# A change to a kernel

A Trainium2 kernel in Tile for eight cores. Each change is traced through the code before it is run; then its result is given, and at the end why.

## The inputs

From the reference program:

~~~python
D_MODEL = 2048
BATCH = 1
SEQ = 256
DEPTH = 2
HEAD_DIM = 64
SGU_WIDTH = D_MODEL // 2
N_SGU_HEADS = SGU_WIDTH // HEAD_DIM
SGU_HEAD_DIM = SGU_WIDTH // N_SGU_HEADS
CHUNK = 128
ATTN_WIDTH = D_MODEL - SGU_WIDTH
N_Q_HEADS = ATTN_WIDTH // HEAD_DIM
N_KV_HEADS = 4
GROUP = N_Q_HEADS // N_KV_HEADS
WINDOW = 128
BLOCK = 128
NUM_BUCKETS = 32
MAX_DISTANCE = 128
IN_WIDTH = 2 * SGU_WIDTH + N_Q_HEADS * HEAD_DIM + 2 * N_KV_HEADS * HEAD_DIM
D_FF = -(-8 * D_MODEL // (3 * 256)) * 256
EPS = 1e-6
NEG_INF = -1e30
kernel_name = "hybrid_sgu_swa_sink_trunk"
_drawn_inputs = setup_float32
def setup_float32(seed: int = 0) -> dict:
    key = jax.random.key(0)
    ks = jax.random.split(key, 20)
    f32 = jnp.float32
    nrm = lambda k, shape, sc: jax.random.normal(k, shape, f32) * sc
    gain = lambda k, shape: 1.0 + 0.02 * jax.random.normal(k, shape, f32)
    return {
        "x": jax.random.normal(ks[0], (BATCH, SEQ, D_MODEL), f32),
        "rel_bias": nrm(ks[1], (NUM_BUCKETS, N_Q_HEADS), 0.1),
        "norm1_g": gain(ks[2], (DEPTH, D_MODEL)),
        "w_in": nrm(ks[3], (DEPTH, D_MODEL, IN_WIDTH), D_MODEL ** -0.5),
        "sgu_norm_g": gain(ks[4], (DEPTH, N_SGU_HEADS, SGU_HEAD_DIM)),
        "sgu_w": nrm(ks[5], (DEPTH, N_SGU_HEADS, CHUNK, CHUNK), CHUNK ** -0.5),
        "sgu_b": gain(ks[6], (DEPTH, N_SGU_HEADS, CHUNK)),
        "q_norm_g": gain(ks[7], (DEPTH, HEAD_DIM)),
        "k_norm_g": gain(ks[8], (DEPTH, HEAD_DIM)),
        "sinks": nrm(ks[9], (DEPTH, N_Q_HEADS), 0.5),
        "out_norm_a": gain(ks[10], (DEPTH, SGU_WIDTH)),
        "out_norm_b": gain(ks[11], (DEPTH, ATTN_WIDTH)),
        "w_out": nrm(ks[12], (DEPTH, D_MODEL, D_MODEL), D_MODEL ** -0.5),
        "norm2_g": gain(ks[13], (DEPTH, D_MODEL)),
        "w_gate": nrm(ks[14], (DEPTH, D_MODEL, D_FF), D_MODEL ** -0.5),
        "w_up": nrm(ks[15], (DEPTH, D_MODEL, D_FF), D_MODEL ** -0.5),
        "w_down": nrm(ks[16], (DEPTH, D_FF, D_MODEL), D_FF ** -0.5),
    }
def setup_float32(seed=0):
    import zlib
    import numpy as np
    out = dict(_drawn_inputs(seed))
    spreads = {}
    factors = {'sgu_norm_g': 7.437,
     'sgu_b': 4.959,
     'q_norm_g': 4.72,
     'k_norm_g': 4.646,
     'out_norm_a': 3.962,
     'out_norm_b': 3.755,
     'norm2_g': 3.852,
     'sinks': 5.55}
    for name, (base, spread) in spreads.items():
        noise = np.random.default_rng([zlib.crc32(name.encode()), seed]).standard_normal(out[name].shape)
        drawn = base * np.exp(spread * noise) if base else spread * noise
        out[name] = __import__('jax').numpy.asarray(drawn.astype(out[name].dtype))
    for name, factor in factors.items():
        out[name] = (out[name] * factor).astype(out[name].dtype)
    return out
def setup_inputs():
    return {k: jnp.asarray(v).astype(jnp.bfloat16) for k, v in setup_float32(0).items()}
~~~

## The kernel

This version passes the check below. Lines that stand in the diff are not repeated here, as marked.

~~~python
import math
import ml_dtypes
import numpy as np
import concourse.bass as bass
from concourse import mybir
BF = mybir.dt.bfloat16
F32 = mybir.dt.float32
F16 = mybir.dt.float16
I32 = mybir.dt.int32
ACT = mybir.ActivationFunctionType
ALU = mybir.AluOpType
AX = mybir.AxisListType
NCORE = 8
D = 2048
KC = 16
DEPTH = 2
FF = 704
FG = ((0, 384), (384, 320))
EPS = 1e-6
NEG = -1e30
GRP = [list(range(8))]
def input_shard_spec():
    ax = ("core_a", "core_b", "hbm")
    return {
        "rel_bias": (None, ax),
        "sgu_norm_g": (None, ax, None),
        "sgu_w": (None, ax, None, None),
        "sgu_b": (None, ax, None),
        "sinks": (None, ax),
        "out_norm_a": (None, ax),
        "out_norm_b": (None, ax),
        "w_out": (None, None, ax),
        "norm2_g": (None, ax),
        "w_gate": (None, None, ax),
        "w_up": (None, None, ax),
        "w_down": (None, ax, None),
    }
def _bucket(n):
    n = np.maximum(n, 0)
    nf = np.maximum(n, 1).astype(np.float32)
    large = 16 + (np.log(nf / np.float32(16)) / np.float32(math.log(8.0)) * np.float32(16)).astype(np.int32)
    return np.where(n < 16, n, np.minimum(large, 31))
def _onehot():
    oh = np.zeros((33, 384), np.float32)
    oh[32, :] = NEG
    for i in range(128, 256):
        oh[32, i] = 0.0
        oh[int(_bucket(np.array([255 - i]))[0]), i] = 1.0
    return oh.astype(ml_dtypes.bfloat16)
def kernel(tc, ins, outs):
    nc = tc.nc
    x_in, out = ins["x"], outs[0]
    bf = ml_dtypes.bfloat16
    c_ident = nc.inline_tensor(np.eye(128, dtype=np.float32).astype(bf), name="c_ident")
    c_anti = nc.inline_tensor(np.eye(128, dtype=np.float32)[::-1].copy().astype(bf), name="c_anti")
    c_mask = nc.inline_tensor(np.triu(np.ones((128, 128), np.float32)).astype(bf), name="c_mask")
    c_oh = nc.inline_tensor(_onehot(), name="c_oh")
    scr = nc.dram_tensor("rb_scr", [2, 384], BF)
    pid = nc.sync.partition_id()
    gpid = nc.gpsimd.partition_id()
    import contextlib
    with contextlib.ExitStack() as st:
        const = st.enter_context(tc.sbuf_pool(name="const", bufs=1))
        wp = st.enter_context(tc.sbuf_pool(name="wp", bufs=1))
        sb = st.enter_context(tc.sbuf_pool(name="sb", bufs=1))
        pz = st.enter_context(tc.psum_pool(name="pz", bufs=1))
        psc = st.enter_context(tc.psum_pool(name="psc", bufs=1))
        ptp = st.enter_context(tc.psum_pool(name="ptp", bufs=2))
        pde = st.enter_context(tc.psum_pool(name="pde", bufs=4))
        xin = []
        for b in range(2):
            xt = const.tile([128, D], BF, name=f"xin{b}")
            xin.append(xt)
        xres = [const.tile([128, 256], F32, name=f"xres{b}") for b in range(2)]
        xown = [const.tile([128, 256], BF, name=f"xown{b}") for b in range(2)]
        win = [wp.tile([128, KC, 512], BF, name=f"win{l}") for l in range(1)] * 2
        wo = [wp.tile([128, KC, 256], BF, name=f"wo{l}") for l in range(1)] * 2
        wg1 = wp.tile([128, KC, 320], BF, name="wg_1")
        wu1 = wp.tile([128, KC, 320], BF, name="wu_1")
        wg = [[wp.tile([128, KC, 384], BF, name=f"wg{l}_0"), wg1] for l in range(2)]
# ... lines 81 to 100 stand in the diff
                for q in range(4):
# ... lines 102 to 120 stand in the diff
        identh = const.tile([128, 128], F16, name="identh")
        nc.gpsimd.tensor_copy(identh[:], ident[:])
        rows = const.tile([34, 128], BF, name="rows")
        nc.scalar.dma_start(out=rows[0:16, :], in_=ins["norm1_g"][0].rearrange("(c p) -> c p", p=128))
        nc.gpsimd.dma_start(
            out=rows[16:18, :], in_=ins["norm1_g"][1, bass.ds(gpid * 256, 256)].rearrange("(c p) -> c p", p=128)
        )
        nc.gpsimd.dma_start(out=rows[18:22, :], in_=ins["norm2_g"][:, :].rearrange("l (c p) -> (l c) p", p=128))
        nc.gpsimd.dma_start(out=rows[22:24, :], in_=ins["out_norm_a"][:, :])
        nc.gpsimd.dma_start(out=rows[24:26, :], in_=ins["out_norm_b"][:, :])
        for h in range(2):
            nc.gpsimd.dma_start(out=rows[26:28, 64 * h : 64 * h + 64], in_=ins["q_norm_g"][:, :])
            nc.gpsimd.dma_start(out=rows[28:30, 64 * h : 64 * h + 64], in_=ins["k_norm_g"][:, :])
        nc.gpsimd.dma_start(out=rows[30:34, :], in_=ins["sgu_b"][:, :, :].rearrange("l h t -> (l h) t"))
        anti = const.tile([128, 128], BF, name="anti")
        nc.gpsimd.dma_start(out=anti[:], in_=c_anti[:, :])
        mask = const.tile([128, 128], BF, name="mask")
        nc.gpsimd.dma_start(out=mask[:], in_=c_mask[:, :])
        oh = const.tile([33, 384], BF, name="oh")
        nc.scalar.dma_start(out=oh[:], in_=c_oh[:, :])
        relb = const.tile([33, 2], BF, name="relb")
        nc.vector.memset(relb[:], 1.0)
        nc.scalar.dma_start(out=relb[0:32, :], in_=ins["rel_bias"][:, :])
        sw = const.tile([128, 4, 128], BF, name="sw")
        nc.gpsimd.dma_start(out=sw[:], in_=ins["sgu_w"][:, :, :, :].rearrange("l h t s -> t (l h) s"))
        gs = const.tile([128, 4, 64], BF, name="gs")
        nc.gpsimd.dma_start(
            out=gs[:].rearrange("p a d -> p (a d)"),
            in_=ins["sgu_norm_g"][:, :, :].rearrange("l h d -> (l h d)").unsqueeze(0).to_broadcast([128, 256]),
        )
        snk = const.tile([128, 4], BF, name="snk")
        nc.gpsimd.dma_start(
            out=snk[:], in_=ins["sinks"][:, :].rearrange("l h -> (l h)").unsqueeze(0).to_broadcast([128, 4])
        )
        G = const.tile([128, 34], F32, name="G")
        pg = ptp.tile([128, 34], BF, name="pg", tag="tp")
        nc.tensor.transpose(pg[:], rows[:], ident[0:34, 0:34])
        nc.vector.tensor_copy(G[:], pg[:])
        SQD = math.sqrt(float(D))
        nc.vector.tensor_scalar(out=G[:, 0:22], in0=G[:, 0:22], scalar1=SQD, scalar2=None, op0=ALU.mult)
        nc.vector.tensor_scalar(out=G[:, 22:26], in0=G[:, 22:26], scalar1=32.0, scalar2=None, op0=ALU.mult)
        nc.vector.tensor_scalar(out=G[:, 28:30], in0=G[:, 28:30], scalar1=8.0, scalar2=None, op0=ALU.mult)
        gs8 = const.tile([128, 4, 64], F32, name="gs8")
        nc.gpsimd.tensor_scalar(out=gs8[:], in0=gs[:], scalar1=8.0, scalar2=None, op0=ALU.mult)
        nsnk = const.tile([128, 4], F32, name="nsnk")
        nc.vector.tensor_scalar(out=nsnk[:], in0=snk[:], scalar1=-1.0, scalar2=None, op0=ALU.mult)
        prb = ptp.tile([2, 384], F32, name="prb", tag="tp")
        nc.tensor.matmul(prb[:], lhsT=relb[:], rhs=oh[:], start=True, stop=True)
        rbs = const.tile([2, 384], BF, name="rbs")
        nc.vector.tensor_copy(rbs[:], prb[:])
        nc.scalar.dma_start(out=scr[:, :], in_=rbs[:])
        T = const.tile([128, 2, 256], BF, name="T")
        nc.scalar.dma_start(out=T[:], in_=bass.AP(scr, 0, [[1, 128], [384, 2], [1, 256]]))
        wT = const.tile([128, 4, 128], BF, name="wT")
        for i in range(4):
            pw = ptp.tile([128, 128], BF, name="pw", tag="tp")
            nc.tensor.transpose(pw[:], sw[:, i, :], ident[:])
            nc.vector.tensor_tensor(out=wT[:, i, :], in0=pw[:], in1=mask[:], op=ALU.mult)
        qTz = [const.tile([128, 2, 128], F16, name=f"qTz{b}") for b in range(2)]
        hbuf = [const.tile([128, 768], BF, name=f"h{b}") for b in range(2)]
        for b in range(2):
            nc.gpsimd.memset(qTz[b][:], 0.0)
            nc.gpsimd.memset(hbuf[b][:, 704:768], 0.0)
        mixs = [const.tile([128, 260], BF, name=f"mixs{b}") for b in range(2)]
        xs = [const.tile([128, 258], F16, name=f"xs{b}") for b in range(2)]
        part = xin
        rA = [const.tile([128, NCORE, 260], BF, name=f"rA{b}") for b in range(2)]
        rD = [const.tile([128, NCORE, 256], BF, name=f"rD{b}") for b in range(2)]
        rX = [const.tile([128, NCORE, 258], F16, name=f"rX{b}") for b in range(2)]
        fin = [const.tile([128, 256], BF, name=f"fin{b}") for b in range(2)]
        xT0 = [const.tile([128, KC, 128], F16, name=f"xT0_{b}") for b in range(2)]
        rF = [t[:].bitcast(BF).rearrange("p c t -> p (c t)").rearrange("p (r f) -> p r f", r=NCORE) for t in xT0]
        kT = [const.tile([128, 256], F16, name=f"kT{l}") for l in range(2)]
# ... lines 194 to 200 stand in the diff
            nc.vector.tensor_scalar(
                out=y[:].bitcast(I32), in0=xh[:].bitcast(I32), scalar1=-0.5, scalar2=float(0x5EF759DF), op0=ALU.mult, op1=ALU.add
            )
            for it in range(2):
                if w == 1:
                    nc.vector.scalar_tensor_tensor(out=t[:], in0=y[:], scalar=y[:], in1=xh[:], op0=ALU.mult, op1=ALU.mult)
                else:
                    nc.vector.tensor_tensor(out=t[:], in0=y[:], in1=y[:], op=ALU.mult)
                    nc.vector.tensor_tensor(out=t[:], in0=t[:], in1=xh[:], op=ALU.mult)
                nc.vector.scalar_tensor_tensor(
                    out=y[:] if it == 0 else dst, in0=t[:], scalar=-1.5, in1=y[:], op0=ALU.add, op1=ALU.mult
                )
        scl = [const.tile([128, 1], F32, name=f"scl{b}") for b in range(2)]
        eps = [const.tile([128, 1], F32, name=f"eps{b}") for b in range(2)]
        def set_eps(b):
            nc.vector.tensor_scalar(
                out=eps[b][:], in0=scl[b][:], scalar1=scl[b][:], scalar2=float(D * EPS), op0=ALU.mult, op1=ALU.mult
            )
        def xstat(b, recv):
            ss = sb.tile([128, 1], F32, name=f"ss{b}", bufs=2)
            v = recv[b][:, :, 256:258].bitcast(F32).rearrange("p r o -> p o r")
            nc.vector.tensor_reduce(out=ss[:], in_=v, axis=AX.X, op=ALU.add)
            r = sb.tile([128, 1], F32, name=f"r{b}", bufs=2)
            rstd(r[:], ss[:], D, eps=eps[b][:])
            nc.vector.tensor_tensor(out=scl[b][:], in0=scl[b][:], in1=r[:], op=ALU.mult)
            set_eps(b)
# ... lines 227 to 236 stand in the diff
                if b == 0:
                    nc.vector.tensor_scalar(out=xn[b][:, cs], in0=xin[b][:, cs], scalar1=scl[b][:], scalar2=None, op0=ALU.mult)
                else:
                    nc.scalar.activation(xn[b][:, cs], xin[b][:, cs], ACT.Copy, scale=scl[b][:])
                for i in range(4):
                    c = 4 * q + i
                    nc.tensor.transpose(px[:, i, :], xn[b][:, 128 * c : 128 * c + 128], identh[:])
                nc.vector.tensor_tensor(
                    out=xT0[b][:, 4 * q : 4 * q + 4, :],
                    in0=px[:],
# ... lines 247 to 285 stand in the diff
                scalar1=r3[:, 2:3],
# ... lines 287 to 304 stand in the diff
                )
            nm = sb.tile([128, 2], F32, name="nm", bufs=2)
            nc.vector.tensor_reduce(out=nm[:], in_=scv, axis=AX.X, op=ALU.max, negate=True)
            nm2 = sb.tile([128, 2], F32, name="nm2", bufs=2)
            nc.vector.tensor_tensor(out=nm2[:], in0=nm[:], in1=nsnk[:, 2 * l : 2 * l + 2], op=ALU.min)
            P = sb.tile([128, 2, 256], BF, name="P", bufs=2)
            den = sb.tile([128, 2], F32, name="den", bufs=2)
            for h in range(2):
                nc.scalar.activation(
                    P[:, h, 0:nk], sc[:, h, 0:nk], ACT.Exp, bias=nm2[:, h : h + 1], accum_out=den[:, h : h + 1]
                )
# ... lines 316 to 355 stand in the diff
                    nc.tensor.matmul(
                        pv[:, h, :], lhsT=PT[:, h, j, :], rhs=vb[l][j][:], start=(j == 0), stop=(j == b)
                    )
            ob = sb.tile([128, 2, 64], BF, name="ob", bufs=2)
# ... lines 360 to 372 stand in the diff
            tx = ptp.tile([128, 2, 128], F16, name="tx", tag="tp")
            for j in range(2):
                nc.tensor.transpose(tx[:, j, :], xb[:, 128 * j : 128 * j + 128], identh[:])
            nc.vector.tensor_tensor(
                out=xs[b][:, 0:256].rearrange("p (j t) -> p j t", j=2),
                in0=tx[:],
# ... lines 379 to 386 stand in the diff
                out=ss[:], in_=rA[b][:, :, 256:260].bitcast(F32).rearrange("p r s -> p s r"), axis=AX.X, op=ALU.add
            )
            rab = sb.tile([128, 2], F32, name="rab", bufs=2)
            rstd(rab[:], ss[:], 1024)
            y = pz.tile([128, 512], F32, name="y", tag="z")
            for half in range(2):
                for c in range(8):
                    nc.tensor.matmul(
                        y[:, 256 * half : 256 * half + 256],
                        lhsT=rA[b][:, c, 128 * half : 128 * half + 128],
                        rhs=wo[l][:, 8 * half + c, :],
# ... lines 398 to 403 stand in the diff
            )
            nc.vector.scalar_tensor_tensor(
                out=xres[b][:], in0=y[:, 256:512], scalar=rab[:, 1:2], in1=t1[:], op0=ALU.mult, op1=ALU.add
# ... lines 407 to 453 stand in the diff
            nc.vector.tensor_tensor(out=a4[:], in0=d[:, 0:4, :], in1=d[:, 4:8, :], op=ALU.add)
            a2 = sb.tile([128, 2, 256], F32, name="a2", bufs=1)
            nc.vector.tensor_tensor(out=a2[:], in0=a4[:, 0:2, :], in1=a4[:, 2:4, :], op=ALU.add)
            a1 = sb.tile([128, 256], F32, name="a1", bufs=1)
            nc.vector.tensor_tensor(out=a1[:], in0=a2[:, 0, :], in1=a2[:, 1, :], op=ALU.add)
            if l + 1 < DEPTH:
# ... lines 460 to 491 stand in the diff
~~~

## The check

Each version is built for the chip and then run in the instruction-level simulator with its race detector on. The run must end, and the outputs must be finite and agree with the reference within bounds. A version can fail by a data race, a semaphore race, a deadlock, NaN or inf, wrong values, a read of memory that it has not written, or a refusal by the build. The simulator fills memory that was never written with NaN and refuses most reads of bytes that still belong to an earlier tile. Tile gives a tile its slot at its first write; tiles of one tag take their slots in the order in which the code first writes them, while other ready work may be reordered; a deadlock over slots is found when the kernel is built.

## Change 1, to the kernel above

~~~diff
--- before.py
+++ after.py
@@ -81,20 +81,36 @@
         wu = [[wp.tile([128, KC, 384], BF, name=f"wu{l}_0"), wu1] for l in range(2)]
         wd = [wp.tile([128, 6, D], BF, name="wd")] * 2
         kvo = (pid // 2) * 64
-        def load_win(l):
-            wi = ins["w_in"][l].rearrange("(c p) n -> p c n", p=128)
-            for q in range(4):
-                cs = slice(4 * q, 4 * q + 4)
-                for i, (off, n) in enumerate(
-                    ((pid * 128, 128), (pid * 128 + 1024, 128), (pid * 128 + 2048, 128), (kvo + 3072, 64), (kvo + 3328, 64))
-                ):
-                    dst = (0, 128, 256, 384, 448)[i]
-                    nc.sync.dma_start(out=win[l][:, cs, dst : dst + n], in_=wi[:, cs, bass.ds(off, n)])
-        def load_wo(l):
+        loads = []
+        def wdma(out, in_, depth=3):
+            d = nc.sync.dma_start(out=out, in_=in_)
+            if depth and len(loads) >= depth:
+                tc.add_manual_dep(
+                    d.ins, loads[-depth].ins.name,
+                    mybir.DependencyInfo(mybir.DependencyClass.Sync, mybir.DependencyReason.DATA),
+                    reason="bounded prefetch",
+                )
+            loads.append(d)
+        def load_win(l, qs=range(4), depth=3):
+            uvq = ins["w_in"][l, :, 0:3072].rearrange("(c p) (i n) -> p c i n", p=128, i=3)
+            kv = ins["w_in"][l, :, 3072:3584].rearrange("(c p) (i n) -> p c i n", p=128, i=2)
+            for q in qs:
+                for c0 in range(4 * q, 4 * q + 4, 2):
+                    cs = slice(c0, c0 + 2)
+                    for c in range(c0, c0 + 2):
+                        wdma(
+                            win[l][:, c, 0:384].rearrange("p (i n) -> p i n", i=3),
+                            uvq[:, c, :, bass.ds(pid * 128, 128)],
+                            depth,
+                        )
+                        wdma(
+                            win[l][:, c, 384:512].rearrange("p (i n) -> p i n", i=2), kv[:, c, :, bass.ds(kvo, 64)], depth
+                        )
+        def load_wo(l, depth=3):
             w = ins["w_out"][l].rearrange("(c p) n -> p c n", p=128)
             for q in range(4):
                 cs = slice(4 * q, 4 * q + 4)
-                nc.sync.dma_start(out=wo[l][:, cs, :], in_=w[:, cs, :])
+                wdma(wo[l][:, cs, :], w[:, cs, :], depth)
         def load_gu(l, groups=(0, 1)):
             for g in groups:
                 o, n = FG[g]
@@ -102,19 +118,24 @@
                     cs = slice(4 * q, 4 * q + 4)
                     for w, t in (("w_gate", wg), ("w_up", wu)):
                         src = ins[w][l].rearrange("(c p) n -> p c n", p=128)
-                        nc.sync.dma_start(out=t[l][g][:, cs, :], in_=src[:, cs, o : o + n])
+                        wdma(t[l][g][:, cs, :], src[:, cs, o : o + n])
         def load_wd(l):
             if l == 0:
                 nc.gpsimd.memset(wd[l][64:128, 5, :], 0.0)
             for k in range(6):
                 n = 128 if k < 5 else 64
-                nc.sync.dma_start(out=wd[l][0:n, k, :], in_=ins["w_down"][l][128 * k : 128 * k + n, :])
-        for b in range(2):
-            nc.sync.dma_start(out=xin[b][:], in_=x_in[0, 128 * b : 128 * b + 128, :])
-        load_win(0)
+                for hf in range(2):
+                    wdma(
+                        wd[l][0:n, k, 1024 * hf : 1024 * hf + 1024],
+                        ins["w_down"][l][128 * k : 128 * k + n, 1024 * hf : 1024 * hf + 1024],
+                    )
+        nc.sync.dma_start(out=xin[0][:], in_=x_in[0, 0:128, :])
+        load_win(0, (0,), 0)
+        nc.sync.dma_start(out=xin[1][:], in_=x_in[0, 128:256, :])
+        load_win(0, (1, 2, 3), 0)
         for b in range(2):
             nc.sync.dma_start(out=xown[b][:], in_=x_in[0, 128 * b : 128 * b + 128, bass.ds(pid * 256, 256)])
-        load_wo(0)
+        load_wo(0, 0)
         load_gu(0)
         ident = const.tile([128, 128], BF, name="ident")
         nc.scalar.dma_start(out=ident[:], in_=c_ident[:, :])
@@ -194,7 +215,7 @@
         vb = [[const.tile([128, 64], BF, name=f"vb{l}{b}") for b in range(2)] for l in range(2)]
         def rstd(dst, src, n, eps=None):
             w = src.shape[1]
-            xh = sb.tile([128, w], F32, name="nxh", bufs=4)
+            xh = sb.tile([128, w], F32, name="nxh", bufs=6)
             y = sb.tile([128, w], F32, name="ny", bufs=4)
             t = sb.tile([128, w], F32, name="nt", bufs=4)
             nc.vector.tensor_scalar(out=xh[:], in0=src, scalar1=float(n * EPS) if eps is None else eps, scalar2=0.5, op0=ALU.add, op1=ALU.mult)
@@ -227,10 +248,17 @@
             return r
         st0 = [const.tile([128, 1], F32, name=f"st0_{b}") for b in range(2)]
         xn = [wd[0][:, b, :].bitcast(F16) for b in range(2)]
-        for b in range(2):
-            nc.scalar.activation(rD[b][:].rearrange("p r f -> p (r f)"), xin[b][:], ACT.Square, accum_out=st0[b][:])
+        hT = [const.tile([128, 6, 128], BF, name=f"hT{b}") for b in range(2)]
+        COL = 1 / 1.95
+        def start(b):
+            if b == 0:
+                nc.scalar.activation(rD[b][:].rearrange("p r f -> p (r f)"), xin[b][:], ACT.Square, accum_out=st0[b][:])
+            else:
+                nc.vector.scalar_tensor_tensor(
+                    out=rD[b][:].rearrange("p r f -> p (r f)"), in0=xin[b][:], scalar=1.0, in1=xin[b][:],
+                    op0=ALU.mult, op1=ALU.mult, accum_out=st0[b][:],
+                )
             rstd(scl[b][:], st0[b][:], D)
-            set_eps(b)
             for q in range(4):
                 px = ptp.tile([128, 4, 128], F16, name="px", tag="tp")
                 cs = slice(512 * q, 512 * q + 512)
@@ -247,39 +275,55 @@
                     in1=G[:, 4 * q : 4 * q + 4].unsqueeze(2).to_broadcast([128, 4, 128]),
                     op=ALU.mult,
                 )
+                yield 400, 0
+            set_eps(b)
             nc.gpsimd.tensor_copy(xres[b][:], xown[b][:])
-        load_wd(0)
         def lhs_x(b, l, c):
             if l == 0:
                 return xT0[b][:, c, :]
             return rX[b][:, c // 2, (c % 2) * 128 : (c % 2) * 128 + 128]
+        WIN_AT = [9000, 12000, 15000, 18000]
+        EXCH = 2200
         def stage_a(l, b):
+            if l == 0 and b == 0:
+                yield "at", WIN_AT[0]
+            if l == 0 and b == 1:
+                load_wd(0)
+            z = (pde if l == 0 else pz).tile([128, 512], F32, name="z", tag="de" if l == 0 else "z")
+            for q in range(4):
+                if l == 0:
+                    yield "at", WIN_AT[q]
+                for c in range(4 * q, 4 * q + 4):
+                    nc.tensor.matmul(z[:], lhsT=lhs_x(b, l, c), rhs=win[l][:, c, :], start=(c == 0), stop=(c == KC - 1))
+                if q < 3:
+                    yield 4 * 512 * COL, 0
+            if b == 1 and l + 1 < DEPTH:
+                load_win(l + 1)
+            yield 4 * 512 * COL, 100
+            return z
+        def stage_b(cc, sem, l, b, z):
+            mx = mixs[b]
+            stats = mx[:, 256:260].bitcast(F32)
             r = xstat(b, rX)[:] if l else 1.0
-            z = pz.tile([128, 512], F32, name="z", tag="z")
-            for c in range(KC):
-                nc.tensor.matmul(z[:], lhsT=lhs_x(b, l, c), rhs=win[l][:, c, :], start=(c == 0), stop=(c == KC - 1))
             uv = sb.tile([128, 256], BF, name=f"uv{b}")
             kv = sb.tile([128, 192], F32, name=f"kv{b}")
             nc.vector.tensor_scalar(out=kv[:], in0=z[:, 256:448], scalar1=r, scalar2=None, op0=ALU.mult)
-            nc.vector.tensor_scalar(out=vb[l][b][:], in0=z[:, 448:512], scalar1=r, scalar2=None, op0=ALU.mult)
-            nc.scalar.activation(uv[:], z[:, 0:256], ACT.Gelu, scale=r)
-            return uv, kv
-        def stage_b(cc, sem, l, b, uv, kv):
-            mx = mixs[b]
-            stats = mx[:, 256:260].bitcast(F32)
+            nc.scalar.activation(uv[:, 128:256], z[:, 128:256], ACT.Gelu, scale=r)
             sq = sb.tile([128, 192], F32, name="sq", bufs=2)
             nc.vector.tensor_tensor(out=sq[:], in0=kv[:, 0:192], in1=kv[:, 0:192], op=ALU.mult)
             s3 = sb.tile([128, 3], F32, name="s3", bufs=2)
             nc.vector.tensor_reduce(out=s3[:], in_=sq[:].rearrange("p (h d) -> p h d", d=64), axis=AX.X, op=ALU.add)
+            s2 = sb.tile([128, 2], F32, name="s2", bufs=2)
+            j0 = sb.tile([128, 128], BF, name="j0", bufs=2)
+            for h in range(2):
+                nc.scalar.activation(
+                    j0[:, 64 * h : 64 * h + 64], uv[:, 128 + 64 * h : 192 + 64 * h], ACT.Square, accum_out=s2[:, h : h + 1]
+                )
+            nc.scalar.activation(uv[:, 0:128], z[:, 0:128], ACT.Gelu, scale=r)
+            nc.scalar.activation(vb[l][b][:], z[:, 448:512], ACT.Copy, scale=r)
             r3 = sb.tile([128, 3], F32, name="r3", bufs=2)
             rstd(r3[:], s3[:], 64)
             qn = sb.tile([128, 4, 64], F16, name="qn", bufs=2)
-            nc.vector.tensor_tensor(
-                out=qn[:, 0:2, :],
-                in0=kv[:, 0:128].rearrange("p (h d) -> p h d", d=64),
-                in1=r3[:, 0:2].unsqueeze(2).to_broadcast([128, 2, 64]),
-                op=ALU.mult,
-            )
             nc.vector.tensor_scalar(
                 out=qn[:, 2:4, :],
                 in0=kv[:, 128:192].unsqueeze(1).to_broadcast([128, 2, 64]),
@@ -287,18 +331,35 @@
                 scalar2=None,
                 op0=ALU.mult,
             )
+            nc.vector.tensor_tensor(
+                out=qn[:, 0:2, :],
+                in0=kv[:, 0:128].rearrange("p (h d) -> p h d", d=64),
+                in1=r3[:, 0:2].unsqueeze(2).to_broadcast([128, 2, 64]),
+                op=ALU.mult,
+            )
+            yield 0, 2000
             tq = ptp.tile([128, 256], F16, name="tq", tag="tp")
+            nc.tensor.transpose(tq[:, 128:256], qn[:, 2:4, :].rearrange("p h d -> p (h d)"), identh[:])
             nc.tensor.transpose(tq[:, 0:128], qn[:, 0:2, :].rearrange("p h d -> p (h d)"), identh[:])
-            nc.tensor.transpose(tq[:, 128:256], qn[:, 2:4, :].rearrange("p h d -> p (h d)"), identh[:])
             nc.vector.tensor_scalar(
                 out=kT[l][:, 128 * b : 128 * b + 128], in0=tq[:, 128:256], scalar1=G[:, 28 + l : 29 + l], scalar2=None, op0=ALU.mult
             )
-            nc.scalar.activation(qTz[b][0:64, 0, :], tq[0:64, 0:128], ACT.Copy, scale=G[0:64, 26 + l : 27 + l])
-            nc.scalar.activation(qTz[b][64:128, 1, :], tq[64:128, 0:128], ACT.Copy, scale=G[64:128, 26 + l : 27 + l])
+            for h in range(2):
+                ps = slice(64 * h, 64 * h + 64)
+                nc.scalar.activation(qTz[b][ps, h, :], tq[ps, 0:128], ACT.Copy, scale=G[ps, 26 + l : 27 + l])
+            rv = sb.tile([128, 2], F32, name="rv", bufs=2)
+            rstd(rv[:], s2[:], 64)
+            vn = sb.tile([128, 2, 64], BF, name="vn", bufs=2)
+            for h in range(2):
+                nc.vector.scalar_tensor_tensor(
+                    out=vn[:, h, :], in0=uv[:, 128 + 64 * h : 192 + 64 * h], scalar=rv[:, h : h + 1],
+                    in1=gs8[:, 2 * l + h, :], op0=ALU.mult, op1=ALU.mult,
+                )
             nk = 128 * (b + 1)
             sc = psc.tile([128, 2, 256], F32, name="sc", tag="sc")
             scv = sc[:, :, 0:nk]
             nc.tensor.matmul(scv, lhsT=anti[:], rhs=T[:, :, 256 - nk : 256], start=True, stop=False, skip_group_check=True)
+            yield 256 * COL, 500
             for h in range(2):
                 nc.tensor.matmul(
                     sc[:, h, 0:nk], lhsT=qTz[b][:, h, :], rhs=kT[l][:, 0:nk], start=False, stop=(h == 1), skip_group_check=True
@@ -316,40 +377,32 @@
             es = sb.tile([128, 2], F32, name="es", bufs=2)
             nc.vector.tensor_tensor(out=es[:], in0=nm2[:], in1=nsnk[:, 2 * l : 2 * l + 2], op=ALU.subtract)
             nc.scalar.activation(es[:], es[:], ACT.Exp)
-            rd = sb.tile([128, 2], F32, name="rd", bufs=2)
-            nc.vector.tensor_tensor(out=rd[:], in0=den[:], in1=es[:], op=ALU.add)
-            nc.vector.reciprocal(rd[:], rd[:])
+            yield 2 * nk * COL, 300
+            pg2 = ptp.tile([128, 128], F32, name="pgate", tag="tp")
+            for h in range(2):
+                nc.tensor.matmul(pg2[:, 64 * h : 64 * h + 64], lhsT=wT[:, 2 * l + h, :], rhs=vn[:, h, :], start=True, stop=True)
+            oa = sb.tile([128, 2, 64], BF, name="oa", bufs=2)
+            for h in range(2):
+                nc.vector.scalar_tensor_tensor(
+                    out=oa[:, h, :], in0=pg2[:, 64 * h : 64 * h + 64], scalar=G[:, 30 + 2 * l + h : 31 + 2 * l + h],
+                    in1=uv[:, 64 * h : 64 * h + 64], op0=ALU.add, op1=ALU.mult,
+                )
+            yield 128 * COL, 600
             tp = ptp.tile([128, 2, 2, 128], BF, name="tpP", tag="tp")
             PT = sb.tile([128, 2, 2, 128], BF, name="PT", bufs=2)
             for h in range(2):
                 for j in range(b + 1):
                     nc.tensor.transpose(tp[:, h, j, :], P[:, h, 128 * j : 128 * j + 128], ident[:])
                 nc.vector.tensor_copy(PT[:, h, 0 : b + 1, :], tp[:, h, 0 : b + 1, :])
-            sv = sb.tile([128, 128], F32, name="sv", bufs=2)
-            nc.vector.tensor_tensor(out=sv[:], in0=uv[:, 128:256], in1=uv[:, 128:256], op=ALU.mult)
-            s2 = sb.tile([128, 2], F32, name="s2", bufs=2)
-            nc.vector.tensor_reduce(out=s2[:], in_=sv[:].rearrange("p (h d) -> p h d", d=64), axis=AX.X, op=ALU.add)
-            rv = sb.tile([128, 2], F32, name="rv", bufs=2)
-            rstd(rv[:], s2[:], 64)
-            vn = sb.tile([128, 2, 64], BF, name="vn", bufs=2)
-            oa = sb.tile([128, 2, 64], BF, name="oa", bufs=2)
-            pg2 = ptp.tile([128, 128], F32, name="pgate", tag="tp")
-            for h in range(2):
-                nc.vector.scalar_tensor_tensor(
-                    out=vn[:, h, :], in0=uv[:, 128 + 64 * h : 192 + 64 * h], scalar=rv[:, h : h + 1],
-                    in1=gs8[:, 2 * l + h, :], op0=ALU.mult, op1=ALU.mult,
-                )
-                nc.tensor.matmul(pg2[:, 64 * h : 64 * h + 64], lhsT=wT[:, 2 * l + h, :], rhs=vn[:, h, :], start=True, stop=True)
-            for h in range(2):
-                nc.vector.scalar_tensor_tensor(
-                    out=oa[:, h, :], in0=pg2[:, 64 * h : 64 * h + 64], scalar=G[:, 30 + 2 * l + h : 31 + 2 * l + h],
-                    in1=uv[:, 64 * h : 64 * h + 64], op0=ALU.add, op1=ALU.mult,
-                )
             j1 = sb.tile([128, 128], BF, name="j1", bufs=2)
             nc.scalar.activation(j1[:], oa[:].rearrange("p h d -> p (h d)"), ACT.Square, accum_out=stats[:, 0:1])
             ta = ptp.tile([128, 128], BF, name="ta", tag="tp")
             nc.tensor.transpose(ta[:], oa[:].rearrange("p h d -> p (h d)"), ident[:])
-            nc.vector.tensor_scalar(out=mx[:, 0:128], in0=ta[:], scalar1=G[:, 22 + l : 23 + l], scalar2=None, op0=ALU.mult)
+            rd = sb.tile([128, 2], F32, name="rd", bufs=2)
+            nc.vector.tensor_tensor(out=rd[:], in0=den[:], in1=es[:], op=ALU.add)
+            nc.vector.reciprocal(rd[:], rd[:])
+            nc.scalar.activation(mx[:, 0:128], ta[:], ACT.Copy, scale=G[:, 22 + l : 23 + l])
+            yield (256 * (b + 1) + 128) * COL, 500
             pv = ptp.tile([128, 2, 64], F32, name="pv", tag="tp")
             for h in range(2):
                 for j in range(b + 1):
@@ -360,13 +413,17 @@
             nc.vector.tensor_tensor(out=ob[:], in0=pv[:], in1=rd[:].unsqueeze(2).to_broadcast([128, 2, 64]), op=ALU.mult)
             j2 = sb.tile([128, 128], BF, name="j2", bufs=2)
             nc.scalar.activation(j2[:], ob[:].rearrange("p h d -> p (h d)"), ACT.Square, accum_out=stats[:, 1:2])
+            yield 128 * (b + 1) * COL, 400
             tb = ptp.tile([128, 128], BF, name="tb", tag="tp")
             nc.tensor.transpose(tb[:], ob[:].rearrange("p h d -> p (h d)"), ident[:])
             nc.vector.tensor_scalar(
                 out=mx[:, 128:256], in0=tb[:], scalar1=G[:, 24 + l : 25 + l], scalar2=None, op0=ALU.mult
             )
-            cc.remote_dma_broadcast_einops(rA[b][:].bitcast(F32), mx[:].bitcast(F32), remote_sem=sem, repeat="R p f -> S p R f")
+            cc.remote_dma_broadcast_einops(
+                rA[b][:].bitcast(F32), mx[:].bitcast(F32), remote_sem=sem, repeat="R p f -> S p R f"
+            )
             cc.wait_inc(sem, 16, acquire=[rA[b][:]])
+            yield 128 * COL, 300 + EXCH
         def send_x(cc, sem, b, xb, gcol):
             j3 = sb.tile([128, 256], BF, name="j3", bufs=2)
             nc.scalar.activation(j3[:], xb[:], ACT.Square, accum_out=xs[b][:, 256:258].bitcast(F32))
@@ -379,8 +436,11 @@
                 in1=G[:, gcol : gcol + 2].unsqueeze(2).to_broadcast([128, 2, 128]),
                 op=ALU.mult,
             )
-            cc.remote_dma_broadcast_einops(rX[b][:].bitcast(F32), xs[b][:].bitcast(F32), remote_sem=sem, repeat="R p f -> S p R f")
+            cc.remote_dma_broadcast_einops(
+                rX[b][:].bitcast(F32), xs[b][:].bitcast(F32), remote_sem=sem, repeat="R p f -> S p R f"
+            )
             cc.wait_inc(sem, 16, acquire=[rX[b][:]])
+            yield 256 * COL, 500 + EXCH
         def stage_c(cc, sem, l, b):
             ss = sb.tile([128, 2], F32, name="ssab", bufs=2)
             nc.vector.tensor_reduce(
@@ -398,6 +458,11 @@
                         start=(c == 0),
                         stop=(c == 7),
                     )
+                if half == 0:
+                    yield 2048 * COL, 0
+            if b == 1 and l + 1 < DEPTH:
+                load_wo(l + 1)
+                load_gu(l + 1, (0,))
             t1 = sb.tile([128, 256], F32, name="t1", bufs=2)
             nc.vector.scalar_tensor_tensor(
                 out=t1[:], in0=y[:, 0:256], scalar=rab[:, 0:1], in1=xres[b][:], op0=ALU.mult, op1=ALU.add
@@ -407,47 +472,81 @@
             )
             xb = sb.tile([128, 256], F16, name="xb", bufs=2)
             nc.vector.tensor_scalar(out=xb[:], in0=xres[b][:], scalar1=scl[b][:], scalar2=None, op0=ALU.mult)
-            send_x(cc, sem, b, xb, 18 + 2 * l)
-        hT = [const.tile([128, 6, 128], BF, name=f"hT{b}") for b in range(2)]
+            yield 2048 * COL, 800
+            yield from send_x(cc, sem, b, xb, 18 + 2 * l)
         def stage_d(l, b):
-            r = xstat(b, rX)
             h = hbuf[b]
+            r = None
             for g, (o, n) in enumerate(FG):
                 pgt = pde.tile([128, 512], F32, name="pgt", tag="de")
                 put = pde.tile([128, 512], F32, name="put", tag="de")
-                for c in range(KC):
-                    lt = rX[b][:, c // 2, (c % 2) * 128 : (c % 2) * 128 + 128]
-                    nc.tensor.matmul(pgt[:, 0:n], lhsT=lt, rhs=wg[l][g][:, c, :], start=(c == 0), stop=(c == KC - 1))
-                    nc.tensor.matmul(put[:, 0:n], lhsT=lt, rhs=wu[l][g][:, c, :], start=(c == 0), stop=(c == KC - 1))
-                sg = sb.tile([128, 384], BF, name="sg", bufs=2)
-                nc.scalar.activation(sg[:, 0:n], pgt[:, 0:n], ACT.Silu, scale=r[:])
-                nc.vector.scalar_tensor_tensor(
-                    out=h[:, o : o + n], in0=put[:, 0:n], scalar=r[:], in1=sg[:, 0:n], op0=ALU.mult, op1=ALU.mult
-                )
-                th = ptp.tile([128, 3, 128], BF, name="th", tag="tp")
-                for j in range(3):
-                    nc.tensor.transpose(th[:, j, :], h[:, 384 * g + 128 * j : 384 * g + 128 * j + 128], ident[:])
-                nc.vector.tensor_copy(hT[b][:, 3 * g : 3 * g + 3, :], th[:])
+                for w, pt in ((wg, pgt), (wu, put)):
+                    for c in range(KC):
+                        lt = rX[b][:, c // 2, (c % 2) * 128 : (c % 2) * 128 + 128]
+                        nc.tensor.matmul(pt[:, 0:n], lhsT=lt, rhs=w[l][g][:, c, :], start=(c == 0), stop=(c == KC - 1))
+                        if c % 4 == 3 and c < KC - 1:
+                            yield 4 * n * COL, 0
+                    if r is None:
+                        r = xstat(b, rX)
+                    if w is wg:
+                        sg = sb.tile([128, 384], F32, name="sg", bufs=2)
+                        rh = sb.tile([128, 1], F32, name="rh", bufs=4)
+                        nc.vector.tensor_scalar(out=rh[:], in0=r[:], scalar1=0.5, scalar2=None, op0=ALU.mult)
+                        nc.scalar.activation(sg[:, 0:n], pt[:, 0:n], ACT.Tanh, scale=rh[:])
+                        gr = sb.tile([128, 384], F32, name="gr", bufs=1)
+                        nc.vector.tensor_scalar(out=gr[:, 0:n], in0=pt[:, 0:n], scalar1=rh[:], scalar2=r[:], op0=ALU.mult, op1=ALU.mult)
+                        nc.vector.scalar_tensor_tensor(
+                            out=sg[:, 0:n], in0=sg[:, 0:n], scalar=1.0, in1=gr[:, 0:n], op0=ALU.add, op1=ALU.mult
+                        )
+                        yield 4 * n * COL, 0
+                if b == 1 and g == 1 and l + 1 < DEPTH:
+                    load_gu(l + 1, (1,))
+                nc.vector.tensor_tensor(out=h[:, o : o + n], in0=put[:, 0:n], in1=sg[:, 0:n], op=ALU.mult)
+                yield 4 * n * COL, 0
+        def th_group(l, b, g):
+            h = hbuf[b]
+            th = ptp.tile([128, 3, 128], BF, name="th", tag="tp")
+            for j in range(3):
+                nc.tensor.transpose(th[:, j, :], h[:, 384 * g + 128 * j : 384 * g + 128 * j + 128], ident[:])
+            nc.scalar.copy(hT[b][:, 3 * g : 3 * g + 3, :], th[:])
         def stage_e(cc, sem, l, b):
-            pd = [pde.tile([128, 512], F32, name="pd", tag="de") for _ in range(4)]
-            for half in range(2):
-                for n in range(4):
-                    for k in range(3):
-                        kk = 3 * half + k
-                        nc.tensor.matmul(
-                            pd[n][:], lhsT=hT[b][:, kk, :], rhs=wd[l][:, kk, 512 * n : 512 * n + 512],
-                            start=(kk == 0), stop=(kk == 5),
-                        )
+            pd = [None] * 4
+            def mm(n, kk):
+                if pd[n] is None:
+                    pd[n] = pde.tile([128, 512], F32, name="pd", tag="de")
+                nc.tensor.matmul(
+                    pd[n][:], lhsT=hT[b][:, kk, :], rhs=wd[l][:, kk, 512 * n : 512 * n + 512],
+                    start=(kk == 0), stop=(kk == 5),
+                )
+            th_group(l, b, 0)
+            yield 384 * COL, 400
+            for n in range(2):
+                for k in range(3):
+                    mm(n, k)
+                yield 1536 * COL, 0
+            th_group(l, b, 1)
+            yield 384 * COL, 0
+            for n in (2, 3):
+                for k in range(3):
+                    mm(n, k)
+                yield 1536 * COL, 0
             for n in range(4):
+                for k in range(3, 6):
+                    mm(n, k)
                 dst = part[b][:, 512 * n : 512 * n + 512]
                 if n % 2 == 0:
                     nc.scalar.copy(dst, pd[n][:])
                 else:
                     nc.vector.tensor_copy(dst, pd[n][:])
+                if n < 3:
+                    yield 1536 * COL, 0
+            if b == 1 and l + 1 < DEPTH:
+                load_wd(l + 1)
             cc.remote_dma_broadcast_einops(
                 rD[b][:], part[b][:].rearrange("p (s f) -> p s f", s=8), remote_sem=sem, rearrange="R p S f -> S p R f"
             )
             cc.wait_inc(sem, 16, acquire=[rD[b][:]])
+            yield 1536 * COL, 700 + EXCH
         def stage_f(cc, sem, l, b):
             d = rD[b]
             a4 = sb.tile([128, 4, 256], F32, name="a4", bufs=1)
@@ -460,32 +559,49 @@
                 nc.vector.tensor_tensor(out=xres[b][:], in0=a1[:], in1=xres[b][:], op=ALU.add)
                 xb = sb.tile([128, 256], F16, name="xb", bufs=2)
                 nc.vector.tensor_scalar(out=xb[:], in0=xres[b][:], scalar1=scl[b][:], scalar2=None, op0=ALU.mult)
-                send_x(cc, sem, b, xb, 16)
+                yield 0, 2600
+                yield from send_x(cc, sem, b, xb, 16)
             else:
                 nc.vector.tensor_tensor(out=fin[b][:], in0=a1[:], in1=xres[b][:], op=ALU.add)
                 cc.remote_dma_broadcast_einops(rF[b], fin[b][:], remote_sem=sem, repeat="R p f -> S p R f")
                 cc.wait_inc(sem, 16, acquire=[rF[b]])
+                yield 0, 2000
+        def chain(cc, sems, b):
+            yield "at", 5000 + 3000 * b
+            yield from start(b)
+            for l in range(DEPTH):
+                z = yield from stage_a(l, b)
+                yield from stage_b(cc, next(sems), l, b, z)
+                yield from stage_c(cc, next(sems), l, b)
+                yield "bulk", 1
+                yield from stage_d(l, b)
+                yield from stage_e(cc, next(sems), l, b)
+                yield "bulk", 0
+                yield from stage_f(cc, next(sems), l, b)
+        def drive(chains):
+            n = len(chains)
+            t, ready, bulk, live = 0.0, [0.0] * n, [0] * n, [True] * n
+            while any(live):
+                idx = [i for i in range(n) if live[i]]
+                now = max(t, min(ready[i] for i in idx))
+                i = min((i for i in idx if ready[i] <= now), key=lambda i: (bulk[i], i))
+                try:
+                    a, d = next(chains[i])
+                except StopIteration:
+                    live[i] = False
+                    continue
+                if a == "at":
+                    ready[i] = max(ready[i], d)
+                elif a == "bulk":
+                    bulk[i] = d
+                else:
+                    t = max(t, now) + a
+                    ready[i] = t + d
         shared = [t[:] for g in (rA, rD, rX, xT0) for t in g]
         with tc.collective(replica_groups=GRP, shared_outs=shared, sems=16) as cc:
-            sems = iter(cc.sems)
-            for l in range(DEPTH):
-                uv = [stage_a(l, b) for b in range(2)]
-                for b in range(2):
-                    stage_b(cc, next(sems), l, b, *uv[b])
-                if l + 1 < DEPTH:
-                    load_win(l + 1)
-                for b in range(2):
-                    stage_c(cc, next(sems), l, b)
-                if l + 1 < DEPTH:
-                    load_wo(l + 1)
-                    load_gu(l + 1, (0,))
-                for b in range(2):
-                    stage_d(l, b)
-                    stage_e(cc, next(sems), l, b)
-                if l + 1 < DEPTH:
-                    load_gu(l + 1, (1,))
-                    load_wd(l + 1)
-                for b in range(2):
-                    stage_f(cc, next(sems), l, b)
+            it = iter(cc.sems)
+            sems = [[next(it) for _ in range(8)] for _ in range(2)]
+            with tc.manual_schedule(engines={mybir.EngineType.PE, mybir.EngineType.Pool}):
+                drive([chain(cc, iter(sems[b]), b) for b in range(2)])
         for b in range(2):
             nc.sync.dma_start(out=out[0, 128 * b : 128 * b + 128, :], in_=rF[b].rearrange("p r f -> p (r f)"))
~~~

### Trace

1. The diff, hunk by hunk.
 - Loaders: `wdma` adds `tc.add_manual_dep` at depth 3. `load_win` splits into per-chunk DMAs, and `load_wd` into halves.
 - `rstd`: `nxh` goes from 4 to 6 buffers.
 - `start(b)`: fills `xT0` through `xn`, which lives in `wd[0]`; the b=1 square moves to VectorE. `hT` moves up.
 - `stage_a`: becomes a generator. `z` uses tag "de" at l=0 and tag "z" at l=1. `load_wd(0)` moves into `stage_a(0,1)`.
 - `stage_b`: readers of `z` move in; yields are inserted, one of them between the bias matmul into `sc` and the score matmuls.
 - `send_x`, `stage_c`, `stage_d`, `stage_e`, `stage_f`: yields; Silu is replaced by Tanh; `sg` becomes F32; `gr` and `rh` are new; `pd` is allocated lazily.
 - `chain`/`drive`: two chains, b=0 and b=1, are interleaved by a modelled clock, under `tc.manual_schedule(engines={mybir.EngineType.PE, mybir.EngineType.Pool})`. Semaphores are dealt 8 per chain.

2. `load_win` shapes. `w_in[l,:,0:3072]` viewed as `(i n)` with i=3 gives n=1024. `bass.ds(pid * 128, 128)` then picks columns pid·128, +1024 and +2048, landing at 0, 128 and 256. The kv part, 512 columns with i=2, gives n=256; `kvo` is (pid//2)·64, landing at 384 and 448. These are the old offsets 3072 and 3328. Layout unchanged.

3. Does `load_wd(0)` overwrite `xn` before its last use, given that `xn[b]` is `wd[0][:, b, :]`? That depends on trace order, so `drive` is run by hand. COL is 0.5128, so 4·512·COL = 1050 and 256·COL = 131.
 - First calls: ready = 5000 and 8000.
 - Chain 0 `start`: 5400, 5800, 6200, 6600, then `"at", WIN_AT[0]`, so ready0 = 9000.
 - Chain 1 `start`: 8400, 8800, 9200.
 - Chain 0 is ready and preferred: `z` q=0, t=10250, then "at" 12000.
 - Chain 1, fourth `start` step: t=10650. Its next call runs `load_wd(0)`.
 Both `start` bodies have been traced by then, so the write follows every `xn` read in program order and Tile's access tracking orders it.

4. The clock continues. Chain 1 q=0 ends at 11700. At 12000 chain 0 q=1 reaches 13050 and chain 1 q=1 reaches 14100. At 15000 the pair reaches 16050 and 17100. At 18000 chain 0 q=3 reaches t=19050 with ready0 = 19150. Chain 1, ready at 18000, does q=3 to t=20100 with ready1 = 20200. The two `z` tiles take two of the four "de" slots, so their interleaved groups lie in separate banks and neither `start` clears the other's bits. `load_win(1)` is traced in chain 1's q=3 step, after chain 0's last matmul on `win`. No wrong weights arise from that.

5. `stage_b`, l=0.
 - t=20100: chain 0 runs to `yield 0, 2000`; ready0 = 22100.
 - t=20200: chain 1 runs to the same yield; ready1 = 22200.
 - now=22100: only chain 0 is ready. It issues the `tq` transposes, then `sc = psc.tile([128, 2, 256], F32, name="sc", tag="sc")` and `nc.tensor.matmul(scv, lhsT=anti[:], ... start=True, stop=False`. It stops at `yield 256 * COL, 500`, giving t=22231 and ready0=22731.
 - now = max(22231, 22200) = 22231: chain 0 is not ready and chain 1 is. Chain 1 issues its own `tq` transposes and its own first matmul into a new `sc` tile.
 - t=22362, ready1=22862. Only at 22731 does chain 0 issue `lhsT=qTz[b][:, h, :] ... start=False`.

6. Are there two slots for `sc`? The pool line is `psc = st.enter_context(tc.psum_pool(name="psc", bufs=1))`, and no hunk alters it. The tile is 2·256·4 = 2048 bytes, one whole bank. `pz` 1, `psc` 1, `ptp` 2 and `pde` 4 already make 8 banks, and the Trainium skill's page on PSUM gives 8 banks per partition. One slot, then.

7. Could the TensorE stream be reordered so chain 0's score matmuls go ahead of chain 1's bias matmul? The emission sits inside `tc.manual_schedule` with `mybir.EngineType.PE` in the set, whose purpose is to keep TensorE in the order `drive` emits. The Trainium skill's TensorE page allows the hardware only to pull LDWEIGHTS ahead; matmuls start and finish in program order. So the TensorE order is: bias(sc0), chain 1's `tq` transposes, bias(sc1), scores(sc0), scores(sc1).
 - bias(sc1) is the first write of chain 1's `sc` and needs the slot of chain 0's.
 - That slot is freed after every access of sc0: bias(sc0), `scores(sc0)`, the `tensor_reduce` into `nm`, and the two Exp activations.
 - scores(sc0) stands behind bias(sc1) on TensorE.
 The cycle closes: bias(sc1) waits for the release of sc0, which waits for scores(sc0), which waits for bias(sc1). It is independent of run-time speed, since `drive` uses only constants.

8. Was this interleaving possible before? The old `stage_b` ran whole for b=0 before b=1, so all accesses of one `sc` preceded the next. The added yield between bias and scores is what separates them.

9. Remaining places.
 - "tp" has two slots; each tile is written within one step and read by VectorE or ScalarE, so it frees without later TensorE work.
 - "de": `stage_e` opens four `pd`. A half-done `pgt` of the other chain left open beneath them would be another cycle of the same kind; whether the timeline reaches it lies behind the stop already found.
 - New operands: the Tanh form gives (tanh(g·r/2)+1)·g·r/2, which is silu(g·r). `gr` reads one PSUM input with two [P,1] F32 scalars; legal. `h` takes `put` from PSUM and `sg` from SBUF, one PSUM input.
 - GpSimd touches only SBUF.
 - Semaphores: per chain b, c, e and f at l=0 need b 1, c 1, e 1, f 1; over two layers that is 8, matching the 8 dealt.
 - SBUF growth is about 3 KiB from `sg`, `gr`, `j0` and `nxh`, less `sv`.
 - Whether `add_manual_dep` takes its two arguments in this direction is not settled by a printed line; the first three loads use depth 0 anyway.

10. Ranking. The `sc` cycle is certain on the emitted order and is met in layer 0, when slots are assigned at build time. Races or wrong values would need the kernel to get past it. The forecast is a deadlock over the single `psc` slot.

Verdict before the run: it deadlocks (chance of passing: 5 in 100).

### Result

The version deadlocked.

~~~text
concourse.bass_interp.DeadlockException: Deadlock detected!
Tile sc_553 (needed by I-554, InstMatmult from kernel.py::361) is waiting for a slot of tag 'sc' (without tag= or offset=, a tile's tag is its name) of pool 'psc' (bufs=1); all of that tag's slots are held by sc_530.
If the tiles on a line above must be live at the same time, raise bufs= for their tag or give some of them another tag.
Core 0, ins I-555, InstMatmult from kernel.py::364 deadlocked waiting for instruction I-554, InstMatmult from kernel.py::361 to start in instruction I-555
Core 0, ins I-556, InstMatmult from kernel.py::364 deadlocked waiting for instruction I-555, InstMatmult from kernel.py::364 to start in instruction I-556
Core 0, ins I-558, InstTensorReduce from kernel.py::368 deadlocked waiting for instruction I-556, InstMatmult from kernel.py::364 to complete in instruction I-558
Core 0, ins I-558, InstTensorReduce from kernel.py::368 deadlocked waiting for instruction I-555, InstMatmult from kernel.py::364 to complete in instruction I-558
Core 0, ins I-560, InstTensorTensor from kernel.py::370 deadlocked waiting for instruction I-558, InstTensorReduce from kernel.py::368 to complete in instruction I-560
Core 0, ins I-563, InstActivation from kernel.py::374 deadlocked waiting for instruction I-558, InstTensorReduce from kernel.py::368 to complete in instruction I-563
Core 0, ins I-563, InstActivation from kernel.py::374 deadlocked waiting for instruction I-556, InstMatmult from kernel.py::364 to complete in instruction I-563
Core 0, ins I-563, InstActivation from kernel.py::374 deadlocked waiting for instruction I-560, InstTensorTensor from kernel.py::370 to complete in instruction I-563
Core 0, ins I-563, InstActivation from kernel.py::374 deadlocked waiting for instruction I-555, InstMatmult from kernel.py::364 to complete in instruction I-563
Core 0, ins I-564, InstActivation from kernel.py::374 deadlocked waiting for instruction I-5
~~~

## Trying a fix

Steps 5 to 7 found it: I-554 is chain 1's bias matmul, `sc_553` its tile and `sc_530` chain 0's; I-555 and I-556 are chain 0's scores. The bias must follow the yield. Step 9's open `pd` case is mended too, by opening the last two later.

~~~diff
--- before.py
+++ after.py
@@ -357,8 +357,8 @@
                 )
             nk = 128 * (b + 1)
+            yield 256 * COL, 500
             sc = psc.tile([128, 2, 256], F32, name="sc", tag="sc")
             scv = sc[:, :, 0:nk]
             nc.tensor.matmul(scv, lhsT=anti[:], rhs=T[:, :, 256 - nk : 256], start=True, stop=False, skip_group_check=True)
-            yield 256 * COL, 500
             for h in range(2):
                 nc.tensor.matmul(
@@ -527,9 +527,9 @@
             th_group(l, b, 1)
             yield 384 * COL, 0
-            for n in (2, 3):
-                for k in range(3):
-                    mm(n, k)
-                yield 1536 * COL, 0
             for n in range(4):
+                if n >= 2:
+                    for k in range(3):
+                        mm(n, k)
+                    yield 1536 * COL, 0
                 for k in range(3, 6):
                     mm(n, k)
~~~

Every access of one `sc` now lies in one step. In `stage_e` at most two `pd` are unfinished, beside one `pgt` or `put` of the other chain; before, chain 1's `pgt`, opened near clock 45348, plus four `pd` needed five slots. Hand-run, tag "z" never has two unfinished tiles, and weights reload before their layer-1 readers. Left-out lines, the SBUF total and races that the deadlock hid remain risks. Chance of passing: 73 in 100.

The patched version passed the check.

The run confirms that both edits together pass, though not on a chip; the `stage_e` edit and the five-slot count have no run of their own. The patch cures the deadlock. It gives up issuing the bias matmul before the wait, and the first-half matmuls of the last two `pd` that covered the second `th_group` copy. The one slot of tag "z" is still held across yields and is safe only by the clock.

## Why change 1 failed

A tag with one slot admits a new tile only after the old tile's last access, while TensorE keeps its emission order under `tc.manual_schedule`; the rule comes from the message read with the code. Before the change, `stage_b` ran whole for each b, which protected the single slot of `psc`.

On a chip. The build stops while the instructions are being ordered, so no program exists and nothing reaches a chip.

The trace in hindsight. Steps 5 to 7 decided it: the clock, the unchanged `bufs=1` and the fixed TensorE order. Recounting `drive` gives the same numbers.

Step 7 read the effect of `tc.manual_schedule` from its name; the message fits that reading.

Step 9's "about 3 KiB" is a loose sum: `sg` and `gr` add 1536 bytes each and `j0` 512, while `sv` returns 1024, so 2560 bytes plus the small `nxh` and `rh` tiles.

Step 9's formula for the Tanh form drops a factor. `gr` multiplies `pt` by `rh` and again by `r`, so `sg` holds (tanh(g·r/2)+1)·g·r²/2, which is r·silu(g·r) and not silu(g·r). The extra r is the one that the old code applied to `put`, and the new product with `put` no longer applies it, so `h` keeps its value.

Step 9 left a similar cycle over "de" open. Carried on by hand, the clock reaches it in layer 0: chain 0 waits 400 after its first `th_group`, chain 1 opens `pgt` in that gap, and chain 0 then opens four `pd` before finishing one. No run shows it, since the failing build stopped at `sc` and the patched version already has the new `stage_e` order.

Step 9 did not test tag "z", which also has one slot, with yields inside `stage_c` and, in layer 1, `stage_a`. The patched version built without a deadlock there.

To carry over. When a kernel's stages become interleaved generators with a fixed TensorE order, list the PSUM tiles live across each yield, over all chains, and check that the tag has a slot for every tile that can be unfinished at once, the one being opened included. A one-slot accumulator opened before a yield and finished after it deadlocks if the other chain opens its own in between.
